# A change to a kernel

A Trainium2 kernel in raw Bass. Each change is traced through the code before it is run; then its result is given, and at the end why.

## The inputs

From the reference program:

~~~python
D_MODEL = 1024
BATCH = 1
SEQ = 512
DEPTH = 1
N_HEADS = 8
HEAD_DIM = 64
V_DIM = 2 * HEAD_DIM
ROPE_THETA = 10000.0
Q_BLOCK = 128
SSM_GROUP = 16
SSM_GROUPS = 32
SSM_WIDTH = SSM_GROUP * SSM_GROUPS
SSM_STATE = 64
DT_MIN = 0.001
DT_MAX = 0.1
D_FF = 2816
CONV_WIDTH = 3
EPS = 1e-6
QK_COLS = N_HEADS * 2 * HEAD_DIM
V_COLS = N_HEADS * V_DIM
GATE_COLS = 2 * D_MODEL
IN_COLS = 2 * QK_COLS + V_COLS + SSM_WIDTH + GATE_COLS
N_ATTN_HEADS = 8
ATTN_WIDTH = N_ATTN_HEADS * HEAD_DIM
DILATED_PATTERNS = ((128, 1), (512, 4), (2048, 16))
SPAN = 128
MAX_DILATION = 16
PAD_MULT = MAX_DILATION * SPAN
LRU_WIDTH = D_MODEL // 2
N_LRU_BLOCKS = 8
LRU_BLOCK = LRU_WIDTH // N_LRU_BLOCKS
CONV_WIDTH_2 = 4
LRU_C = 8.0
MIX_WIDTH = ATTN_WIDTH + LRU_WIDTH
IN_WIDTH = 3 * ATTN_WIDTH + 2 * LRU_WIDTH
D_FF_2 = 4 * D_MODEL
NORM_EPS = 1e-6
_drawn_inputs = setup_inputs
def setup_inputs(seed=0):
    out = dict(first_inputs(seed))
    for name, value in second_inputs(seed + 1).items():
        if name != "x":
            out[name + "_2"] = value
    return out
def setup_inputs(seed=0):
    import zlib
    import numpy as np
    out = dict(_drawn_inputs(seed))
    spreads = {}
    factors = {'q_norm_gain': 4.401,
     'k_norm_gain': 5.575,
     'lambda_q1': 64.0,
     'subln_gain': 3.762,
     'ssm_a_re': 64.0,
     'ssm_a_im': 32.296,
     'ssm_log_dt': 34.336,
     'ssm_b_re': 45.744,
     'ssm_b_im': 46.008,
     'ssm_c_re': 45.88,
     'ssm_c_im': 45.752,
     'b_glu': 49.986,
     'norm2_gain': 3.644,
     'conv_b': 3.052,
     'b_rgate_2': 64.0,
     'b_igate_2': 64.0,
     'mix_norm_pre_2': 7.285,
     'mix_norm_post_2': 8.0,
     'mlp_norm_pre_2': 8.0,
     'mlp_norm_post_2': 8.0,
     'conv_b_2': 8.0}
    for name, (base, spread) in spreads.items():
        noise = np.random.default_rng([zlib.crc32(name.encode()), seed]).standard_normal(out[name].shape)
        drawn = base * np.exp(spread * noise) if base else spread * noise
        out[name] = __import__('jax').numpy.asarray(drawn.astype(out[name].dtype))
    for name, factor in factors.items():
        out[name] = (out[name] * factor).astype(out[name].dtype)
    return out
~~~

## The kernel

This version passes the check below. Parts that the changes do not touch are left out, as marked.

~~~python
from contextlib import ExitStack
import concourse.bass as bass
from concourse import mybir
P = 128
T = 512
D = 1024
KT = D // P
HEADS = 8
QB = T // P
FF1 = 2816 // P
FF2 = 4096 // P
SSM_T = 512 // P
LANE_T = 2048 // P
PAIRS = 4
LRU_T = 512 // P
CHUNK = 8
STEP = 8
NCH = T // STEP
GRP = 16
EPS = 1e-6
LAM_INIT = 0.8 - 0.6
TWO_PI = 6.283185307179586
RING = 4
BIG = 12582912.0
# ... lines 25 to 27 left out
ALU = mybir.AluOpType
ACT = mybir.ActivationFunctionType
AX = mybir.AxisListType
C_ID, C_ONES, C_BLK, C_ROT, C_MULT, C_EPS, C_EPS64, C_HPI = 0, 128, 256, 384, 512, 1024, 1025, 1026
N_CONST = 1028
M_ID, M_TRI, M_UNI = 0, 128, 256
N_MASK = 256 + 512
PARAMS = {}
# ... lines 36 to 42 left out
N_PARAM = _at
def chunks_of(tiles):
    return [(a, min(a + CHUNK, tiles)) for a in range(0, tiles, CHUNK)]
def ffn_order(tiles):
    n = len(chunks_of(tiles))
    out = [("up", 0)]
    for c in range(1, n):
        out += [("up", c), ("down", c - 1)]
    return out + [("down", n - 1)]
GATES_FIRST, GATES_LAST = (8, 9, 10, 11, 12, 13, 14, 15, 0, 1, 2, 3), (4, 5, 6, 7)
# ... lines 53 to 72 left out
UNITS = unit_order()
UNIT = {name: n for n, name in enumerate(UNITS)}
TILE = {}
TILES_AFTER = []
_o = 0
for _n in UNITS:
    if _n[0] in ("glu", "ssm"):
        TILE[(_n[0], 2 * _n[1])] = _o
        TILE[(_n[0], 2 * _n[1] + 1)] = _o + 1
        _o += 2
    else:
        TILE[_n] = _o
        _o += 1
    TILES_AFTER.append(_o)
SPLIT = {}
_o = 0
for _n, _w in (("norm1", 8), ("g", 4), ("s", 4), ("o", 8), ("mix", 8), ("norm2", 8), ("act", FF1),
               ("norm3", 8), ("rec", 4), ("norm4", 8), ("act2", FF2)):
    SPLIT[_n] = _o
    _o += _w
GR_AT = [[], [0], [1], [], [2, 3]]
SRC = {}
_o = 0
for _n, _w in (("norm1", 8), ("s", 4), ("mix", 8), ("norm2", 8), ("act", FF1), ("norm3", 8), ("rec", 4),
               ("act2", FF2)):
    SRC[_n] = _o
    _o += _w
(L_DT, L_Z, L_TH, L_N, L_R, L_MAG, L_TANH, L_S, L_C, L_SIN, L_CM1, L_COS, L_NR, L_NI, L_CR, L_CI,
 L_T1, L_T2, L_T3, L_C2, L_S2, L_C4, L_S4, L_M8) = range(24)
PI_1, PI_2, PI_3 = 6.28125, 0.0019350051879882812, 3.0199159795074593e-07
def aux_order():
    x, y, s = [("stat", 1), "lam", "kt"], [], []
    for name in ("bt", ("er", 0), ("er", 1), "e", ("y", 0), ("y", 1), "yt"):
        s += [(name, 0), (name, 1)]
    for h in range(HEADS + 2):
        g = h - 1
        if 0 <= g < HEADS:
            x.append(("vt", g))
            s += [("s", g, 0), ("s", g, 1)]
        if h >= 2:
            y.append(("pv", h - 2))
        if 0 <= g < HEADS:
            s += [("t", g, 0), ("t", g, 1)]
        if h < HEADS:
            x.append(("ssq_k", h))
        if h >= 2:
            y.append(("ssq_o", h - 2))
        if 0 <= g < HEADS:
            s += [("s", g, 2), ("s", g, 3)]
        if h < HEADS:
            x.append(("ssq_q", h))
        if 0 <= g < HEADS:
            s += [("t", g, 2), ("t", g, 3)]
    x += [("stat", 2), ("stat", 3)]
    for t in range(LRU_T):
        x.append(("rg", t))
        y.append(("ig", t))
    for j in range(PAIRS + 1):
        if j > 0:
            for i in (0, 2):
                s += [("p", j - 1, i), ("p", j - 1, i + 1), ("t2", j - 1, i), ("t2", j - 1, i + 1)]
            y.append(("pv2", j - 1))
        if j < PAIRS:
            x.append(("vt2", j))
    x += [("stat", n) for n in (4, 5, 6)]
    return x, y, s
EXPS = {name: n for n, name in enumerate(u for u in aux_order()[2] if u[0] in ("s", "p"))}
XUSE, YUSE, SUSE = ({name: n for n, name in enumerate(names)} for names in aux_order())
def build(nc, weights, x_dram, consts, rope, masks, params, ssm_b, ssm_c, lru_w, out):
    with ExitStack() as ctx:
        def sb(name, shape, dt=F32, scope=ctx):
            return scope.enter_context(nc.sbuf_tensor(name, shape, dt))
        def sem(name):
            return ctx.enter_context(nc.semaphore(name))
# ... lines 147 to 154 left out
        hid = sb("hid", [P, KT, T])
# ... lines 156 to 164 left out
                gt = sb("gt", [P, 2, LANE_T, STEP + 1, GRP], scope=s)
                toep = sb("toep", [P, 2 * LANE_T, P], scope=s)
# ... lines 167 to 210 left out
        ra, ii = acc[:, 0:4], acc[:, 4:8]
        pr2 = acc[:, 0:4].rearrange("p (n c) t -> p n c t", c=2)
        pt2 = acc[:, 4:8].rearrange("p (n c) (b q) -> p n c b q", c=2, q=P)
        with ExitStack() as s:
            act2_hi = sb("act2_hi", [P, 2, CHUNK, T], F32R, scope=s)
            act2_lo = sb("act2_lo", [P, 2, CHUNK, T], F32R, scope=s)
            rel = sb("rel", [P, T], scope=s)
            rstd_sq = sb("rstd_sq", [P, T], scope=s)
            nrm_t = sb("nrm_t", [P, T], scope=s)
        sq_sum = rstd
        b_in = gates[:, 4:6, :].rearrange("p a t -> p (a t)").rearrange("p (s r m) -> p s r m", r=2, m=P)
        c_in = gates[:, 6:8, :]
        u_rows = pairs[:].rearrange("p a t -> p (a t)").rearrange("p (g c) -> p g c", c=NCH)
        mag_t = gates[:, 6:8, :].rearrange("p a t -> p (a t)").rearrange("p (n c) -> p n c", c=NCH)
        b_lane = hid[:, 4:6, :]
        c_eff = hid[:, 6, :].rearrange("p (r n c) -> p r n c", r=2, c=GRP)
        b_eff = hid[:, 7, :].rearrange("p (r n c) -> p r n c", r=2, c=GRP)
        turn_t = y5[:].rearrange("p a t -> p (a t)").rearrange("p (r n c) -> p r n c", r=2, c=NCH)
        e_lane = toep[:].rearrange("p (r n) m -> p r n m", r=2)
        gt_flat = gt[:].rearrange("p r n d c -> p (r n d c)")
        toep_flat = toep[:].rearrange("p g m -> p (g m)")
        e_flat = e_sb[:].rearrange("p r n m -> p (r n m)")
        vz = e_flat[:, 0:2 * LANE_T * NCH].rearrange("p (r n c) -> p r n c", r=2, c=NCH)
        v_m = e_flat[:, 2 * LANE_T * NCH:4 * LANE_T * NCH].rearrange("p (r n c) -> p r n c", r=2, c=NCH)
        y_tok = [a.rearrange("p (t s m) -> p t s m", t=2, s=STEP) for a in
                 (hid[0:NCH, 4:8, :].rearrange("p a t -> p (a t)"), e_flat[0:NCH, 0:2 * LANE_T * NCH])]
        states_t = turn_t
        kt = rstd[:].rearrange("p (s m) -> p s m", m=P)
        msk_raw = gates[:, 0:2, :].rearrange("p a t -> p (a t)")[:, 0:N_MASK]
        kq_sq = [sqr[:, 0], sqr[:, 1], nrm[:, 0]]
        u_dram = nc.dram_tensor("u_dram", (2 * LANE_T, GRP, STEP, NCH), F32).ap()
        k_dram = nc.dram_tensor("k_dram", (2 * LANE_T, GRP, P), F32).ap()
        def mix(m):
            return gates[:, 8 + m]
        def psum(name, shape):
            return ctx.enter_context(nc.psum_tensor(name, shape, F32))
        pg = [psum(f"pg{b}", [P, T]) for b in range(2)]
        px, py = psum("px", [P, T]), psum("py", [P, T])
        ps = [psum(f"ps{b}", [P, 2, T]) for b in range(2)]
        w_landed = [sem(f"w_landed{s}") for s in range(RING)]
        hi_done = sem("hi_done")
        lo_in = [sem(f"lo_in{s}") for s in range(RING)]
        tile_done = sem("tile_done")
        pg_free = [sem(f"pg_free{b}") for b in range(2)]
        px_full, px_free = sem("px_full"), sem("px_free")
        py_full, py_free = sem("py_full"), sem("py_free")
        ps_full, ps_free = sem("ps_full"), [sem(f"ps_free{b}") for b in range(2)]
        src_done, xhi_done, xlo_done = sem("src_done"), sem("xhi_done"), sem("xlo_done")
        x_landed = [sem(f"x_landed{n}") for n in range(4)]
        m_landed = sem("m_landed")
# ... lines 261 to 278 left out
        ident = cst[:, C_ID:C_ID + P]
# ... lines 280 to 284 left out
        def par(name, i=0):
            a, w = PARAMS[name]
            return prm[:, a + i:a + i + 1]
        def pars(name):
            a, w = PARAMS[name]
            return prm[:, a:a + w]
        def cc(i):
            return cst[:, i:i + 1]
        def evacuated(eng, name):
            eng.wait_ge(pg_free[TILE[name] % 2], TILE[name] // 2 + 1)
        def px_read(eng, name):
            eng.wait_ge(px_free, XUSE[name] + 1)
        def py_read(eng, name):
            eng.wait_ge(py_free, YUSE[name] + 1)
        def ps_read(eng, name):
            eng.wait_ge(ps_free[SUSE[name] % 2], SUSE[name] // 2 + 1)
        def ps_ready(eng, name):
            eng.wait_ge(ps_full, SUSE[name] + 1)
            return ps[SUSE[name] % 2]
        block = ctx.enter_context(nc.Block())
        @block.sync
        def _(sp):
            for n in range(4):
                sp.dma_start(hid[:, 2 * n:2 * n + 2], x_dram[:, 2 * n:2 * n + 2]).then_inc(x_landed[n], 16)
            def weights_to(u):
                sp.dma_start(w_raw[:, u], weights[u].rearrange("p (k m) -> p k m", k=KT)).then_inc(w_landed[u], 16)
# ... lines 311 to 319 left out
            def next_weights(u):
                sp.wait_ge(lo_in[u % RING], 16 * (u // RING))
                sp.dma_start(w_raw[:, u % RING], weights[u].rearrange("p (k m) -> p k m", k=KT))\
                    .then_inc(w_landed[u % RING], 16)
            for u in range(RING, 2 * RING):
                next_weights(u)
            for t in range(SSM_T):
                evacuated(sp, ("u", t))
                sp.dma_start(u_dram.rearrange("g i s c -> (g i) (s c)")[P * t:P * t + P], hid[:, t]).then_inc(u_out, 16)
                if t < 3:
                    next_weights(2 * RING + t)
# ... lines 331 to 336 left out
            sp.wait_ge(kt_made, 1)
            sp.dma_start(k_dram.rearrange("(s j) i m -> (j i) s m", j=STEP), kt).then_inc(k_out, 16)
            sp.wait_ge(toep_zero, 1)
            sp.wait_ge(k_out, 16)
            for r in range(STEP):
                sp.dma_start(toep[GRP * r:GRP * r + GRP, :, GRP * (STEP - 1 - r):P],
                             k_dram[:, :, 0:GRP * (r + 1)].rearrange("g i m -> i g m")).then_inc(k_in, 16)
            def weights_range(first, end):
                inner, outer = -(-first // RING), end // RING
                for u in range(first, inner * RING):
                    next_weights(u)
                with sp.Fori(inner, outer) as r:
                    for s in range(RING):
                        sp.wait_ge(lo_in[s], r * 16)
                        sp.dma_start(w_raw[:, s], weights[r * RING + s].rearrange("p (k m) -> p k m", k=KT))\
                            .then_inc(w_landed[s], 16)
                for u in range(outer * RING, end):
                    next_weights(u)
            def swap_halves(h, name, n):
                evacuated(sp, (name, h))
                if h > 0:
                    sp.wait_ge(roped, 2 * h + n - 1)
                for b in range(0, P, 64):
                    sp.dma_start(kq_rot[b:b + 32, n], kq_raw[b + 32:b + 64, n]).then_inc(swapped[n], 16)
                    sp.dma_start(kq_rot[b + 32:b + 64, n], kq_raw[b:b + 32, n]).then_inc(swapped[n], 16)
# ... lines 362 to 369 left out
            for k in range(KT):
                sp.wait_ge(fin_pool if k % 2 else fin_done, k // 2 + 1)
                sp.dma_start(out[:, k], hid[:, k]).then_inc(stored, 16)
            sp.wait_ge(stored, 16 * KT)
        @block.gpsimd
        def _(pool):
            def lo(u, s):
                pool.wait_ge(hi_done, u + 1)
                pool.dma_start(w_lo[:, s], w_raw[:, s], accum_op=ALU.add).then_inc(lo_in[s], 16)
# ... lines 379 to 381 left out
            ps_read(pool, (("er", 1), 1))
            pool.memset(toep[:], 0.0).then_inc(toep_zero, 1)
            for v in range(11, len(UNITS)):
                lo(v, v % RING)
            for m in range(1, KT, 2):
                pool.wait_ge(fin_mul, m + 1)
                pool.tensor_tensor(hid[:, m], hid[:, m], acc[:, m], ALU.add).then_inc(fin_pool, 1)
        @block.tensor
        def _(pe):
# ... lines 391 to 406 left out
            def named(name, xh, xl, **kw):
                tile(UNIT[name], TILE[name], xh, xl, **kw)
            def model(t_hi, t_lo):
                return (lambda k: t_hi[:, k]), (lambda k: t_lo[:, k])
            XH, XL = model(x_hi, x_lo)
            def x_use(name):
                if XUSE[name] > 0:
                    pe.wait_ge(px_free, XUSE[name])
            def y_use(name):
                if YUSE[name] > 0:
                    pe.wait_ge(py_free, YUSE[name])
            def s_use(name):
                n = SUSE[name]
                if n >= 2:
                    pe.wait_ge(ps_free[n % 2], n // 2)
                return ps[n % 2]
            def statistic(n):
                x_use(("stat", n))
                pe.wait_ge(sq_read, (KT - 2) * (n if n < 5 else n - 1))
                pe.matmul(px[:], ones, sq_sum[:], start=True, stop=False)
                pe.wait_ge(sq_done, KT * n)
                pe.matmul(px[:], ones, sqr[:, (KT - 1) % 2], start=False, stop=True).then_inc(px_full, 1)
            def stat5(k):
                if k == 0:
                    x_use(("stat", 5))
                pe.wait_ge(sq_done, KT * 4 + k + 1)
                pe.matmul(px[:], ones, sqr[:, k % 2], start=k == 0, stop=k == KT - 1)\
                    .then_inc(px_full if k == KT - 1 else sq5_read, 1)
# ... lines 435 to 437 left out
            pe.wait_ge(lam_dve, 1)
            pe.matmul(px[:, 0:2], ones, lam_t[:, 0:2], start=True, stop=True).then_inc(px_full, 1)
            def input_turns():
                pe.wait_ge(s_landed, 32)
                for r in range(2):
                    bank = s_use(("bt", r))
                    for t in range(SSM_T):
                        last = pe.transpose(bank[:, 0, P * t:P * t + P], b_in[:, t, r, :], ident)
                    last.then_inc(ps_full, 1)
            def flat(bank):
                return bank[:].rearrange("p a t -> p (a t)")
            def into_turns(half):
                for r in range(2):
                    bank = flat(s_use((("er", half), r)))
                    pe.wait_ge(e_made, r + 1)
                    for n in range(LANE_T // 2):
                        last = pe.transpose(bank[:, P * n:P * n + P], e_lane[:, r, LANE_T // 2 * half + n, :], ident)
                    last.then_inc(ps_full, 1)
            def chunk_inputs():
                ps_read(pe, (("er", 1), 0))
                ps_read(pe, (("er", 1), 1))
                pe.wait_ge(u_in, 16 * STEP)
                for r in range(2):
                    bank = flat(s_use(("e", r)))
                    for n in range(LANE_T):
                        for h in range(2):
                            last = pe.matmul(bank[64 * h:64 * h + 64, NCH * n:NCH * n + NCH],
                                             e_sb[:, r, n, 64 * h:64 * h + 64], u_rows[:, 2 * n + h, :], start=True, stop=True)
                    last.then_inc(ps_full, 1)
            def kernels():
                x_use("kt")
                pe.wait_ge(g_made, 1)
                for t in range(SSM_T):
                    for r in range(2):
                        for q in range(4):
                            n = 4 * t + q
                            last = pe.matmul(px[32 * q:32 * q + 32, P * t:P * t + P], b_lane[:, r, 32 * n:32 * n + 32],
                                             gt[:, r, n, 0:STEP, :].rearrange("p d c -> p (d c)"), start=r == 0, stop=r == 1)
                last.then_inc(px_full, 1)
            def chunk_outputs(half):
                banks = [flat(s_use((("y", half), h))) for h in range(2)]
                pe.wait_ge(states, 1)
                pe.wait_ge(k_in, 16 * STEP)
                for n in range(LANE_T // 2):
                    m = LANE_T // 2 * half + n
                    for h in range(2):
                        pe.matmul(banks[h][0:NCH, P * n:P * n + P], u_rows[:, 2 * m + h, :], toep[:, 2 * m + h, :],
                                  start=True, stop=False)
                    for r in range(2):
                        for h in range(2):
                            rows = slice(64 * h, 64 * h + 64)
                            last = pe.matmul(banks[h][0:NCH, P * n:P * n + P], states_t[rows, r, m, :],
                                             gt[rows, r, m, 1:STEP + 1, :].rearrange("p d c -> p (d c)"),
                                             start=False, stop=r == 1)
                            if n == LANE_T // 2 - 1 and r == 1:
                                last.then_inc(ps_full, 1)
            def output_turns(half):
                bank = s_use(("yt", half))
                ps_read(pe, (("y", half), 0))
                ps_read(pe, (("y", half), 1))
                for t in range(2):
                    for step in range(STEP):
                        last = pe.transpose(bank[:, t, NCH * step:NCH * step + NCH], y_tok[half][:, t, step, :],
                                            ident[0:NCH, 0:NCH])
                last.then_inc(ps_full, 1)
            behind = {2: [lambda: into_turns(0)], 3: [lambda: into_turns(1)], 5: [chunk_inputs], 6: [kernels],
                      10: [lambda: chunk_outputs(0), lambda: chunk_outputs(1)],
                      11: [lambda: output_turns(0), lambda: output_turns(1)]}
            for t in range(SSM_T):
                named(("u", t), XH, XL, first_split=SPLIT["norm1"] if t == 0 else None)
                if t == 0:
                    input_turns()
            for n, g in enumerate(GATES_FIRST):
                named(("gate", g), XH, XL)
                for step in behind.get(n, ()):
                    step()
            def scores(h, i):
                bank, w = s_use(("s", h, i)), P * (i + 1)
                pe.wait_ge(roped, 2 * h + 2)
                for c in range(2):
                    r = slice(64 * c, 64 * c + 64)
                    pe.matmul(bank[:, c, 0:w], qq[r, h % 2, P * i:P * i + P], kk[r, h % 2, 0:w], start=True, stop=False)
                for c in range(2):
                    last = pe.matmul(bank[:, c, P * i:w], ident_b, msk[:, M_TRI:M_TRI + P], start=False, stop=True)
                last.then_inc(ps_full, 1)
            def turn(h, i):
                bank = s_use(("t", h, i))
                pe.wait_ge(combed, 4 * h + i + 1)
                for j in range(i + 1):
                    last = pe.transpose(bank[:, 0, P * j:P * j + P], pa[:, i % 2, P * j:P * j + P], ident)
                last.then_inc(ps_full, 1)
            def kq_sums(h, name, n):
                x_use(("ssq_" + name, h))
                evacuated(pe, (name, h))
                pe.matmul(px[:], block_ones, kq_sq[n], start=True, stop=True).then_inc(px_full, 1)
            def glu(m):
                tile(UNIT[("glu", m // 2)], TILE[("glu", m)], *model(g_hi, g_lo), first_split=SPLIT["g"] if m == 0 else None,
                     ks=range(4), off=4 * (m % 2))
            def ssm(n):
                for m in (2 * n, 2 * n + 1):
                    tile(UNIT[("ssm", n)], TILE[("ssm", m)], *model(s_hi, s_lo),
                         first_split=SPLIT["s"] if m == 0 else None, ks=range(4), off=4 * (m % 2))
# ... lines 540 to 548 left out
            for h in range(1, HEADS + 2):
# ... lines 550 to 586 left out
                if h >= 2:
                    y_use(("ssq_o", h - 2))
                    pe.wait_ge(o_sq, h - 1)
                    pe.matmul(py[:], ones, kq_sq[2], start=True, stop=True).then_inc(py_full, 1)
                if attends:
                    scores(g, 2)
# ... lines 593 to 600 left out
            MH, ML = model(mix_hi, mix_lo)
# ... lines 602 to 620 left out
            def lru_gate(t):
                for c, (bank, use, full, name) in enumerate(((px, x_use, px_full, "rg"), (py, y_use, py_full, "ig"))):
                    use((name, t))
                    if c == 0:
                        pe.wait_ge(xc_done, 3 * t + 3)
                        pe.wait_ge(l_landed, 16)
                    pe.matmul(bank[:], lru_b[:, c, t], xc[:, t], start=True, stop=True).then_inc(full, 1)
            for t in range(LRU_T):
                named(("xr", t), XH, XL, first_split=SPLIT["norm3"] if t == 0 else None)
                if t > 0:
                    lru_gate(t - 1)
            def scores2(j, i):
                bank, w = s_use(("p", j, i)), P * (i + 1)
                for c in range(2):
                    r = slice(64 * c, 64 * c + 64)
                    pe.matmul(bank[:, c, 0:w], qq2[r, j % 2, P * i:P * i + P], kk2[r, j % 2, 0:w], start=True, stop=False)
                for c in range(2):
                    last = pe.matmul(bank[:, c, 0:w], ident_b, msk[:, M_UNI + T - w:M_UNI + T], start=False, stop=True)
                last.then_inc(ps_full, 1)
            def turn2(j, i):
                bank = s_use(("t2", j, i))
                pe.wait_ge(combed, 4 * (HEADS + j) + i + 1)
                for c in range(2):
                    for b in range(i + 1):
                        last = pe.transpose(bank[:, c, P * b:P * b + P], pr2[:, i % 2, c, P * b:P * b + P], ident)
                last.then_inc(ps_full, 1)
            def values2(j, i):
                if i == 0:
                    y_use(("pv2", j))
                ps_read(pe, ("t2", j, i))
                for b in range(i + 1):
                    for c in range(2):
                        r = slice(64 * c, 64 * c + 64)
                        last = pe.matmul(py[r, P * i:P * i + P], vv2[:, b, r], pt2[:, i % 2, c, b, :],
                                         start=b == 0, stop=b == i)
                if i == QB - 1:
                    last.then_inc(py_full, 1)
# ... lines 658 to 699 left out
            def last_pair(k):
                if k >= 4:
                    pe.wait_ge(xlo_done, SPLIT["rec"] + k - 3)
                if k == 3:
                    py_read(pe, ("pv2", PAIRS - 1))
# ... lines 705 to 709 left out
        def _(act):
            sent = {}
            def put(ins, s):
                ins.then_inc(s, 1)
                sent[s.name] = sent.get(s.name, 0) + 1
                return sent[s.name]
            def hi(u):
                if u >= len(UNITS):
                    return
                s = u % RING
                act.wait_ge(w_landed[s], 16 * (u // RING + 1))
                if u >= RING:
                    act.wait_ge(tile_done, TILES_AFTER[u - RING])
                act.activation(w_hi[:, s], w_raw[:, s], ACT.Copy)
                put(act.activation(w_lo[:, s], w_raw[:, s], ACT.Copy, scale=-1.0), hi_done)
            def ahead(name):
                hi(UNIT[name] + RING - 1)
            def done(name):
                act.wait_ge(tile_done, TILE[name] + 1)
                return pg[TILE[name] % 2][:]
            def free(ins, name):
                ins.then_inc(pg_free[TILE[name] % 2], 1)
            def px_ready(name):
                act.wait_ge(px_full, XUSE[name] + 1)
            def py_ready(name):
                act.wait_ge(py_full, YUSE[name] + 1)
            def split_hi(group, k, dst, src):
                act.wait_ge(src_done, SRC[group] + k + 1)
                put(act.activation(dst, src, ACT.Copy), xhi_done)
            def square(n, k, src):
                if k >= 2 and n == 5:
                    act.wait_ge(sq5_read, k - 1)
                elif k >= 2:
                    act.wait_ge(sq_read, (KT - 2) * (n - 1 if n < 5 else n - 2) + max(1, k - 2))
                elif n > 1:
                    act.wait_ge(px_full, XUSE[("stat", n - 1)] + 1)
                put(act.activation(sqr[:, k % 2], src, ACT.Square), sq_done)
            def ln_and_exp():
                act.preload_act_table_set("natural_log_exp_and_others")
            def inverse_root(n, dst, power=-0.5):
                if n > 1:
                    ln_and_exp()
                px_ready(("stat", n))
                act.activation(dst[:], px[:], ACT.Ln, bias=cc(C_EPS), scale=1.0 / D).then_inc(px_free, 1)
                px_read(act, ("stat", n))
                put(act.activation(dst[:], dst[:], ACT.Exp, scale=power), rstd_ready)
# ... lines 756 to 779 left out
            for t in range(SSM_T):
                if t > 0:
                    ahead(("u", t))
                a = done(("u", t))
                free(act.activation(hid[:, t].rearrange("p (s c) -> p s c", c=NCH), a.rearrange("p (c s) -> p s c", s=STEP),
                                    ACT.Copy), ("u", t))
                if t == 0:
                    for r in range(2):
                        act.activation(b_lane[:, r], ps_ready(act, ("bt", r))[:, 0, :], ACT.Copy)\
                            .then_inc(ps_free[SUSE[("bt", r)] % 2], 1)
            def gate(g):
                ahead(("gate", g))
                free(act.activation(gates[:, g], done(("gate", g)), ACT.Sigmoid), ("gate", g))
            for n, g in enumerate(GATES_FIRST):
                gate(g)
                if n in (2, 3):
                    for r in range(2):
                        use = (("er", n - 2), r)
                        act.activation(e_sb[:, r, LANE_T // 2 * (n - 2):LANE_T // 2 * (n - 1), :].rearrange("p n m -> p (n m)"),
                                       ps_ready(act, use)[:].rearrange("p a t -> p (a t)"), ACT.Copy)\
                            .then_inc(ps_free[SUSE[use] % 2], 1)
                if n == 6:
                    px_ready("kt")
                    act.activation(rstd[:], px[:], ACT.Copy).then_inc(px_free, 1)
                if n == 10:
                    for half in range(2):
                        for h in range(2):
                            use = (("y", half), h)
                            bank = ps_ready(act, use)
                            for t in range(2):
                                ins = act.activation(
                                    y_tok[half][:, t].rearrange("p s (q h c) -> p h q s c", h=2, c=GRP)[:, h],
                                    bank[0:NCH, t, :].rearrange("p (q s c) -> p q s c", s=STEP, c=GRP), ACT.Copy)
                            ins.then_inc(ps_free[SUSE[use] % 2], 1)
                if n == 11:
                    for half in range(2):
                        use = ("yt", half)
                        bank = ps_ready(act, use)
                        for t in range(2):
                            ins = act.activation(y5[:, 2 * half + t].rearrange("p (c s) -> p s c", s=STEP),
                                                 bank[:, t].rearrange("p (s c) -> p s c", c=NCH), ACT.Gelu_apprx_tanh)
                        ins.then_inc(ps_free[SUSE[use] % 2], 1)
            ps_read(act, ("yt", 0))
            ps_read(act, ("yt", 1))
            for t in range(SSM_T):
                put(act.activation(g_hi[:, t], y5[:, t], ACT.Copy), xhi_done)
            act.dma_start(rtab[:], rope).then_inc(r_landed, 16)
            def exps(use, dst, w, i, negmax, sums):
                act.wait_ge(maxed, EXPS[use] + 1)
                bank = ps_ready(act, use)
                for c in range(2):
                    kw = {"accum_out": sums[:, i % 2, 2 + c:3 + c]} if sums is not None else {}
                    ins = act.activation(dst[:, c, 0:w], bank[:, c, 0:w], ACT.Exp, bias=negmax[:, i % 2, c:c + 1], **kw)
                    ins.then_inc(ps_free[SUSE[use] % 2] if c else act_c, 1)
            def exps1(h, i):
                if 4 * h + i >= 2:
                    act.wait_ge(combed, 4 * h + i - 1)
                exps(("s", h, i), pr[:, i % 2], P * (i + 1), i, soft, soft)
            def turned(h, i):
                w = P * (i + 1)
                bank = ps_ready(act, ("t", h, i))
                act.activation(pt[:, 0:i + 1, P * i:w], bank[:, 0, 0:w].rearrange("p (j q) -> p j q", q=P), ACT.Copy)\
                    .then_inc(ps_free[SUSE[("t", h, i)] % 2], 1)
            def kq_out(h, name, n, gain):
                a = done((name, h))
                if h > 0:
                    act.wait_ge(roped, 2 * h - 1 + n)
                act.activation(kq_sq[n], a, ACT.Square)
                free(act.activation(kq_raw[:, n], a, ACT.Copy, scale=par(gain)), (name, h))
            def head_root(use, n, eps, scale, ready):
                if use[0] == "ssq_o":
                    py_ready(use)
                    act.activation(kq_rs[:, n], py[:], ACT.Ln, bias=cc(eps), scale=scale).then_inc(py_free, 1)
                    py_read(act, use)
                else:
                    px_ready(use)
                    act.activation(kq_rs[:, n], px[:], ACT.Ln, bias=cc(eps), scale=scale).then_inc(px_free, 1)
                    px_read(act, use)
                put(act.activation(kq_rs[:, n], kq_rs[:, n], ACT.Exp, scale=-0.5), ready)
            def glu(m):
                if m % 2 == 0:
                    ahead(("glu", m // 2))
                a = done(("glu", m))
                free(act.activation(hid[:, m], a, ACT.Sigmoid, bias=par("b_glu", m)), ("glu", m))
            def late_gate(g):
                ahead(("gate", g))
                free(act.activation(gates[:, g], done(("gate", g)), ACT.Copy), ("gate", g))
# ... lines 867 to 881 left out
            for h in range(1, HEADS + 2):
# ... lines 883 to 889 left out
                if attends:
                    px_ready(("vt", g))
                    act.activation(vv[:, g % 2], px[:].rearrange("p (j d) -> p j d", d=P), ACT.Copy).then_inc(px_free, 1)
                    exps1(g, 0)
                    exps1(g, 1)
# ... lines 895 to 898 left out
                if h >= 2:
                    py_ready(("pv", h - 2))
                    put(act.activation(kq_sq[2], py[:], ACT.Square), o_sq)
                    act.activation(hid[:, h - 2], py[:], ACT.Copy).then_inc(py_free, 1)
                if h < HEADS:
                    ahead(("q", h))
# ... lines 905 to 930 left out
            for m in range(KT):
                ahead(("attn", m))
                if m == 2:
                    act.wait_ge(xlo_done, SPLIT["o"] + KT)
                    act.dma_start(hid[:], x_dram).then_inc(x2_landed, 16)
                split_hi("mix", m, mix_hi[:, m], mix(m))
            for m in range(KT):
# ... lines 938 to 973 left out
            def lru_gate(t):
                px_ready(("rg", t))
                act.activation(ra[:, t], px[:], ACT.Sigmoid, bias=par("b_r", t)).then_inc(px_free, 1)
                py_ready(("ig", t))
                act.activation(ii[:, t], py[:], ACT.Sigmoid, bias=par("b_i", t)).then_inc(py_free, 1)
# ... lines 979 to 985 left out
            def turned2(j, i):
                w = P * (i + 1)
                bank = ps_ready(act, ("t2", j, i))
                act.activation(pt2[:, i % 2, :, 0:i + 1, :], bank[:, :, 0:w].rearrange("p c (b q) -> p c b q", q=P), ACT.Copy)\
                    .then_inc(ps_free[SUSE[("t2", j, i)] % 2], 1)
            def exps2(j, i):
                n = 4 * j + i
                if n >= 2:
                    ps_ready(act, ("t2", (n - 2) // 4, (n - 2) % 4))
                exps(("p", j, i), pr2[:, i % 2], P * (i + 1), i, soft2, None)
            for j in range(PAIRS + 1):
# ... lines 997 to 1032 left out
                if j < PAIRS:
                    px_ready(("vt2", j))
                    act.activation(vv2[:], px[:].rearrange("p (b d) -> p b d", d=P), ACT.Copy).then_inc(px_free, 1)
            for m in range(KT):
                ahead(("out2", m))
# ... lines 1038 to 1073 left out
        def _(dve):
            sent = {}
            def put(ins, s):
                ins.then_inc(s, 1)
                sent[s.name] = sent.get(s.name, 0) + 1
                dve.wait_ge(s, sent[s.name])
            def link(ins):
                put(ins, dve_c)
            def done(name):
                dve.wait_ge(tile_done, TILE[name] + 1)
                return pg[TILE[name] % 2][:]
            def free(ins, name):
                ins.then_inc(pg_free[TILE[name] % 2], 1)
                evacuated(dve, name)
            def tt_(out_, a, b, op=ALU.mult):
                return dve.tensor_tensor(out_, a, b, op)
            def stt(out_, a, s, b, op0=ALU.mult, op1=ALU.mult):
                return dve.scalar_tensor_tensor(out_, a, s, b, op0, op1)
            def ts(out_, a, s1, op0, s2=None, op1=ALU.bypass):
                return dve.tensor_scalar(out_, a, s1, s2, op0, op1)
            def split_lo(n, dst, src, hi_):
                dve.wait_ge(xhi_done, n + 1)
                put(tt_(dst, src, hi_.bitcast(F32), ALU.subtract), xlo_done)
            def root_ready(n):
                dve.wait_ge(rstd_ready, n)
            def add_squares(n, k):
                if 1 <= k < KT - 1:
                    dve.wait_ge(sq_done, KT * (n - 1) + k + 1)
                    put(tt_(sq_sum[:], sqr[:, 0] if k == 1 else sq_sum[:], sqr[:, k % 2], ALU.add), sq_read)
            def scaled(group, m, gain, last=KT - 1):
                put(ts(nrm[:, m % 2], hid[:, m], par(gain, m), ALU.mult), src_done)
                for k in ([m - 1] if m > 0 else []) + ([m] if m == last else []):
                    split_lo(SPLIT[group] + k, x_lo[:, k], nrm[:, k % 2], x_hi[:, k])
# ... lines 1107 to 1120 left out
            def L(i):
                return lane[:, i]
# ... lines 1123 to 1157 left out
            def times(dst, t0, a, b, c, d, op):
                tt_(dst, a, b)
                link(tt_(t0, c, d))
                return tt_(dst, dst, t0, op)
            def square_of(c, n, qc, qn):
                tt_(L(qc), L(c), L(c))
                tt_(L(L_T3), L(n), L(n))
                link(tt_(L(qn), L(c), L(n)))
                tt_(L(qc), L(qc), L(L_T3), ALU.subtract)
                link(ts(L(qn), L(qn), 2.0, ALU.mult))
# ... lines 1168 to 1173 left out
                def top(i):
                    return pw[:, i, n:n + 1, :].broadcast_to([P, n, LANE_T])
# ... lines 1176 to 1184 left out
            def powers(i, d):
                return pw[:, i, 0:d].rearrange("p d (n o) -> p n d o", o=1).broadcast_to([P, LANE_T, d, GRP])
            def spread(a, d):
                return a.rearrange("p n (o c) -> p n o c", o=1).broadcast_to([P, LANE_T, d, GRP])
            def narrow(wide):
                return wide.rearrange("p r (n h c) -> p r n h c", h=2, c=GRP)
# ... lines 1191 to 1205 left out
            def scalar(i):
                return lane[:, i, :].rearrange("p (n o) -> p n o", o=1).broadcast_to([P, LANE_T, GRP])
# ... lines 1208 to 1238 left out
                def at_n(i):
                    return lane[:, i, :].rearrange("p (t o) -> p t o", o=1).broadcast_to([P, LANE_T, n])
# ... lines 1241 to 1263 left out
            def lanes(bank):
                return bank[:].rearrange("p a t -> p (a t)").rearrange("p (n c) -> p n c", c=NCH)
# ... lines 1266 to 1268 left out
            tt_(vz[:, 0], in_re, co)
            tt_(v_m[:, 1], in_re, si).then_inc(ps_free[0], 1)
            tt_(vz[:, 1], in_im, co)
            tt_(v_m[:, 0], in_im, si).then_inc(ps_free[1], 1)
            ps_read(dve, ("e", 0))
            ps_read(dve, ("e", 1))
# ... lines 1275 to 1310 left out
            for m in range(SSM_T):
                split_lo(SPLIT["s"] + m, s_lo[:, m], y5[:, m], s_hi[:, m])
            def maximum(use, w, i, s):
                bank = ps_ready(dve, use)
                put(dve.tensor_reduce(s[:, i % 2, 0:2], bank[:, :, 0:w], AX.X, ALU.max, negate=True), maxed)
            def combine(h, i):
                w, s = P * (i + 1), soft[:, i % 2]
                ps_read(dve, ("s", h, i))
                link(dve.reciprocal(s[:, 4:6], s[:, 2:4]))
                link(ts(s[:, 5:6], s[:, 5:6], lam_t[:, 5:6], ALU.mult))
                link(ts(pr[:, i % 2, 1, 0:w], pr[:, i % 2, 1, 0:w], s[:, 5:6], ALU.mult))
                n = 4 * h + i
                if n >= 2:
                    ps_ready(dve, ("t", (n - 2) // 4, (n - 2) % 4))
                put(stt(pa[:, i % 2, 0:w], pr[:, i % 2, 0, 0:w], s[:, 4:5], pr[:, i % 2, 1, 0:w], ALU.mult, ALU.add), combed)
            def turned(h, i):
                w = P * (i + 1)
                bank = ps_ready(dve, ("t", h, i))
                dve.tensor_copy(pt[:, 0:i + 1, P * i:w], bank[:, 0, 0:w].rearrange("p (j q) -> p j q", q=P))\
                    .then_inc(ps_free[SUSE[("t", h, i)] % 2], 1)
                ps_read(dve, ("t", h, i))
            def rope_step(h, name, n, ready, dst):
                evacuated(dve, (name, h))
                tt_(rope_a[:], kq_raw[:, n], rtab[:, 0])
                dve.wait_ge(swapped[n], 64 * (h + 1))
                link(tt_(kq_rot[:, n], kq_rot[:, n], rtab[:, 1]))
                link(tt_(rope_a[:], rope_a[:], kq_rot[:, n], ALU.add))
                dve.wait_ge(ready, h + 1)
                put(tt_(dst[:, h % 2], rope_a[:], kq_rs[:, n]), roped)
            def ssm_out(n):
                for m in (2 * n, 2 * n + 1):
                    free(tt_(mix(m), done(("ssm", m)), gates[:, 8 + m]), ("ssm", m))
# ... lines 1343 to 1392 left out
            def taps(i, n):
                col, t = (i, FF1 + i)[n], cnv[:, i % 2, n]
                dve.wait_ge(cnv_act, 2 * i + n + 1)
                link(stt(t[:, 1:T], cu[:, n, 0:T - 1], par("cw", 44 + col), t[:, 1:T], ALU.mult, ALU.add))
                put(stt(t[:, 2:T], cu[:, n, 0:T - 2], par("cw", col), t[:, 2:T], ALU.mult, ALU.add), cnv_done)
            def product(i):
                dve.wait_ge(silu_done, i + 1)
                put(tt_(hsrc[:, i % 2], cnv[:, i % 2, 0], cnv[:, i % 2, 1]), src_done)
# ... lines 1401 to 1434 left out
            def lru_factor(t):
                dve.wait_ge(la_done, t + 1)
                link(tt_(nrm[:, t % 2], ra[:, t], ra[:, t]))
                put(stt(tt[:, t], nrm[:, t % 2], 1.0, tt[:, t], ALU.add, ALU.mult), tt_dve)
                py_read(dve, ("ig", t))
                link(tt_(ii[:, t], ii[:, t], xc[:, t]))
            def recurrence(t):
                dve.wait_ge(tt_act, t + 1)
                link(tt_(ii[:, t], ii[:, t], tt[:, t]))
                put(dve.tensor_tensor_scan(xc[:, t], ra[:, t], ii[:, t], 0.0, ALU.mult, ALU.add), lru_h)
# ... lines 1445 to 1455 left out
            def combine2(j, i):
                w, s = P * (i + 1), soft2[:, i % 2]
                ps_read(dve, ("p", j, i))
                for c in range(2):
                    link(dve.tensor_tensor_reduce(pr2[:, i % 2, c, 0:w], pr2[:, i % 2, c, 0:w], mult[:, T - w:T], 1.0, 0.0,
                                                  ALU.mult, ALU.add, s[:, 2 + c:3 + c]))
                link(dve.reciprocal(s[:, 4:6], s[:, 2:4]))
                ts(pr2[:, i % 2, 0, 0:w], pr2[:, i % 2, 0, 0:w], s[:, 4:5], ALU.mult)
                put(ts(pr2[:, i % 2, 1, 0:w], pr2[:, i % 2, 1, 0:w], s[:, 5:6], ALU.mult), combed)
            def turned2(j, i):
                w = P * (i + 1)
                bank = ps_ready(dve, ("t2", j, i))
                dve.tensor_copy(pt2[:, i % 2, :, 0:i + 1, :], bank[:, :, 0:w].rearrange("p c (b q) -> p c b q", q=P))\
                    .then_inc(ps_free[SUSE[("t2", j, i)] % 2], 1)
                ps_read(dve, ("t2", j, i))
            def gr_out(t):
                free(tt_(sqr[:, t % 2], done(("gr", t)), rstd[:]), ("gr", t))
# ... lines 1473 to 1540 left out
    def tiles(w, m):
        return w[:, m * P:(m + 1) * P].reshape(-1, P, P).transpose(1, 0, 2)
# ... lines 1543 to 1563 left out
def _constants():
# ... lines 1565 to 1585 left out
    rope = np.stack([np.tile(np.cos(ang.astype(np.float64)), (4, 1)), np.tile(np.sin(ang.astype(np.float64)), (4, 1))], axis=1)
    return c, m, rope.astype(np.float32)
def _parameters(i):
    import numpy as np
    def cols(a):
        return np.asarray(a).reshape(-1, P).T
    def lanes(a):
        return np.asarray(a).reshape(LANE_T, P).T
# ... lines 1594 to 1596 left out
    parts = {
# ... lines 1598 to 1600 left out
        "qg": cols(np.tile(i["q_norm_gain"][0], 2)), "kg": cols(np.tile(i["k_norm_gain"][0], 2)),
# ... lines 1602 to 1625 left out
def kernel(**inputs):
# ... lines 1627 to 1637 left out
    args = [nc.dram_tensor(n, a.shape, mybir.dt.from_np(a.dtype), kind="ExternalInput").ap() for n, a in arrays.items()]
    args.append(nc.dram_tensor("out", (P, KT, T), F32, kind="ExternalOutput").ap())
# ... lines 1640 to 1643 left out
~~~

## The check

Each version is built for the chip and then run in the instruction-level simulator with its race detector on. The run must end, and the outputs must be finite and agree with the reference within bounds. A version can fail by a data race, a semaphore race, a deadlock, NaN or inf, wrong values, a read of memory that it has not written, or a refusal by the build. The simulator fills memory that was never written with NaN and refuses most reads of bytes that still belong to an earlier tile. The race detector takes semaphore waits and drains, with what follows from them, as order. Queue order serves between TensorE's matmuls and transposes, except in the row-tile case below; on another engine it does not order a compute instruction's write after an earlier compute instruction's read, whatever the distance. It also counts as data races, when nothing orders them, two engines on one PSUM bank and 32-partition quadrant, reads included; two matmuls from different row tiles of one tiling mode into one bank and quadrant; and two Pool instructions in which different Q7 cores both read or both write the same 16 partitions, the cores being counted from each operand's start partition. A wait on an engine's compute instruction covers its earlier compute instructions. Most reads of SBUF or PSUM bytes last written under another tensor's name are refused, padding included.

## Change 1, to the kernel above

~~~diff
--- before.py
+++ after.py
@@ -102,7 +102,7 @@
 PI_1, PI_2, PI_3 = 6.28125, 0.0019350051879882812, 3.0199159795074593e-07
 def aux_order():
     x, y, s = [("stat", 1), "lam", "kt"], [], []
-    for name in ("bt", ("er", 0), ("er", 1), "e", ("y", 0), ("y", 1), "yt"):
+    for name in ("bt", ("er", 0), ("er", 1), "e", "y", "yt"):
         s += [(name, 0), (name, 1)]
     for h in range(HEADS + 2):
         g = h - 1
@@ -233,7 +233,7 @@
         vz = e_flat[:, 0:2 * LANE_T * NCH].rearrange("p (r n c) -> p r n c", r=2, c=NCH)
         v_m = e_flat[:, 2 * LANE_T * NCH:4 * LANE_T * NCH].rearrange("p (r n c) -> p r n c", r=2, c=NCH)
         y_tok = [a.rearrange("p (t s m) -> p t s m", t=2, s=STEP) for a in
-                 (hid[0:NCH, 4:8, :].rearrange("p a t -> p (a t)"), e_flat[0:NCH, 0:2 * LANE_T * NCH])]
+                 (hid[:, 4:6, :].rearrange("p a t -> p (a t)"), hid[:, 6:8, :].rearrange("p a t -> p (a t)"))]
         states_t = turn_t
         kt = rstd[:].rearrange("p (s m) -> p s m", m=P)
         msk_raw = gates[:, 0:2, :].rearrange("p a t -> p (a t)")[:, 0:N_MASK]
@@ -475,30 +475,35 @@
                                              gt[:, r, n, 0:STEP, :].rearrange("p d c -> p (d c)"), start=r == 0, stop=r == 1)
                 last.then_inc(px_full, 1)
             def chunk_outputs(half):
-                banks = [flat(s_use((("y", half), h))) for h in range(2)]
+                bank = flat(s_use(("y", half)))
                 pe.wait_ge(states, 1)
                 pe.wait_ge(k_in, 16 * STEP)
-                for n in range(LANE_T // 2):
-                    m = LANE_T // 2 * half + n
-                    for h in range(2):
-                        pe.matmul(banks[h][0:NCH, P * n:P * n + P], u_rows[:, 2 * m + h, :], toep[:, 2 * m + h, :],
-                                  start=True, stop=False)
-                    for r in range(2):
-                        for h in range(2):
-                            rows = slice(64 * h, 64 * h + 64)
-                            last = pe.matmul(banks[h][0:NCH, P * n:P * n + P], states_t[rows, r, m, :],
-                                             gt[rows, r, m, 1:STEP + 1, :].rearrange("p d c -> p (d c)"),
-                                             start=False, stop=r == 1)
-                            if n == LANE_T // 2 - 1 and r == 1:
-                                last.then_inc(ps_full, 1)
+                for t in range(2):
+                    for w in range(4):
+                        ends = []
+                        for side in range(2):
+                            q, h = 2 * side + w // 2, w % 2 if side == 0 else 1 - w % 2
+                            ends.append((slice(64 * side, 64 * side + 64), 4 * (2 * half + t) + q, h,
+                                         T * t + P * (2 * (w // 2) + h)))
+                        for cols, m, h, at in ends:
+                            pe.matmul(bank[cols, at:at + P], u_rows[:, 2 * m + h, :], toep[:, 2 * m + h, :],
+                                      start=True, stop=False)
+                        for r in range(2):
+                            for cols, m, h, at in ends:
+                                rows = slice(64 * h, 64 * h + 64)
+                                last = pe.matmul(bank[cols, at:at + P], states_t[rows, r, m, :],
+                                                 gt[rows, r, m, 1:STEP + 1, :].rearrange("p d c -> p (d c)"),
+                                                 start=False, stop=r == 1)
+                last.then_inc(ps_full, 1)
             def output_turns(half):
                 bank = s_use(("yt", half))
-                ps_read(pe, (("y", half), 0))
-                ps_read(pe, (("y", half), 1))
+                ps_read(pe, ("y", half))
                 for t in range(2):
                     for step in range(STEP):
-                        last = pe.transpose(bank[:, t, NCH * step:NCH * step + NCH], y_tok[half][:, t, step, :],
-                                            ident[0:NCH, 0:NCH])
+                        for side in range(2):
+                            rows = slice(64 * side, 64 * side + 64)
+                            last = pe.matmul(bank[rows, t, NCH * step:NCH * step + NCH], y_tok[half][rows, t, step, :],
+                                             ident[rows, rows], start=True, stop=True)
                 last.then_inc(ps_full, 1)
             behind = {2: [lambda: into_turns(0)], 3: [lambda: into_turns(1)], 5: [chunk_inputs], 6: [kernels],
                       10: [lambda: chunk_outputs(0), lambda: chunk_outputs(1)],
@@ -803,14 +808,12 @@
                     act.activation(rstd[:], px[:], ACT.Copy).then_inc(px_free, 1)
                 if n == 10:
                     for half in range(2):
-                        for h in range(2):
-                            use = (("y", half), h)
-                            bank = ps_ready(act, use)
-                            for t in range(2):
-                                ins = act.activation(
-                                    y_tok[half][:, t].rearrange("p s (q h c) -> p h q s c", h=2, c=GRP)[:, h],
-                                    bank[0:NCH, t, :].rearrange("p (q s c) -> p q s c", s=STEP, c=GRP), ACT.Copy)
-                            ins.then_inc(ps_free[SUSE[use] % 2], 1)
+                        use = ("y", half)
+                        bank = ps_ready(act, use)
+                        for t in range(2):
+                            ins = act.activation(y_tok[half][:, t].rearrange("p s (w c) -> p w s c", c=GRP),
+                                                 bank[:, t, :].rearrange("p (w s c) -> p w s c", s=STEP, c=GRP), ACT.Copy)
+                        ins.then_inc(ps_free[SUSE[use] % 2], 1)
                 if n == 11:
                     for half in range(2):
                         use = ("yt", half)
~~~

### Trace

1. The hunks, in order.
   - `aux_order`: four bank uses `(("y",half),h)` become two, `("y",0)` and `("y",1)`. This shifts `SUSE`, and so the `ps_full` and `ps_free` values.
   - `y_tok`: half 0 moves from `hid[0:NCH,4:8]` to `hid[:,4:6]`. Half 1 moves from a part of `e_sb` to `hid[:,6:8]`.
   - `chunk_outputs`: one `ps` tensor per half, with output partitions 0-63 and 64-127 and a new matmul order.
   - `output_turns`: 128-column transposes become pairs of 64x64 matmuls with `ident[rows, rows]`.
   - ACT evacuation at `n == 10`: two instructions per half, over all 128 partitions.

2. Use numbers. The new list is bt 0,1; er 2-5; e 6,7; y 8,9; yt 10,11; heads from 12. It was y 8-11, yt 12,13, heads from 14. Two uses are removed, so every later parity stays. The literal `ps_free[0]` and `ps_free[1]` for e still match 6 and 7. Later waits are computed from `SUSE`, and `EXPS` filters on "s" and "p" only, so it is unchanged.

3. Semaphore values. `s_use(("y",0))`: n=8 waits `ps_free[0]` >= 4, given by bt0, er, er and e0. `("y",1)`: n=9 waits `ps_free[1]` >= 4.
   - Each `chunk_outputs` ends with one `last.then_inc(ps_full, 1)`, so the counts are 9 and 10, which ACT's `ps_ready` expects.
   - ACT increments once per half, on the t=1 instruction: `ps_free[0]`=5, `ps_free[1]`=5. `output_turns(0)` waits `ps_free[0]` >= 5 twice over; `output_turns(1)` waits `ps_free[1]` >= 5.
   - yt brings `ps_full` to 11 and 12. PE issues y0, y1, yt0, yt1, with a gate tile between; ACT consumes in that order. No cycle appears.

4. Indices of `chunk_outputs`. The old lane was m = 8*half+n at column 128n, so n = 4t+q. The new lane is m = 4*(2*half+t)+q, the same set.
   - First trip, half 0, t 0, w 0: side 0 has q=0, h=0, at=0; side 1 has q=2, h=1, at=128.
   - w=1: side 0 has q=0, h=1, at=128; side 1 has q=2, h=0, at=0.
   - Middle trip, w=2: side 0 has q=1, h=0, at=256; side 1 has q=3, h=1, at=384.
   - Last, half 1, t 1, w 3: side 0 has q=1, h=1, at=512+384; side 1 has q=3, h=0, at=512+256, m=15.
   Each side fills blocks 0..3 of each 2 KiB bank once, so all 128 partitions and 1024 columns are written. Each `at:at+P` stays inside bank t.

5. Channel order. Block 2*(q%2)+h on side q//2 should be channel 64*side+16*block+c, which equals 32q+16h+c. The old `(q h c)` layout gave 32q+16h+c. ACT maps `(w s c)` to `p s (w c)`, so the inner m is 16w+c, 64 wide; 2*8*64 = 1024 matches two `hid` slices. `output_turns` takes K = 64 chunks of a side, M = 64 channels, and writes partitions 64*side onward at columns 64*step. The unchanged Gelu reader sees partition = channel, column = (s c). The values agree.

6. Does the second `start=True` destroy an open group? Side 0 and side 1 are open together in one bank. The Trainium skill's PSUM page says the zero region is the bank times the quadrants written, and that groups in different quadrants are independent. Side 0 clears quadrants 0-1, side 1 clears 2-3. Within a side, the group at w is finished (r=1) before w+1 starts, and cleared bits leave data in place. Accumulation is sound.

7. Row tiles. Are two different row tiles writing one bank and quadrant?
   - Inside one w, the states matmuls are tile (64h, 0) and (64(1-h), 64), in different quadrants. r=0 and r=1 of one side share a tile.
   - Across w the row flips: w=0 side 0 uses row tile 0, w=1 side 0 uses row tile 64, both into bank t, quadrants 0-1. This is the sharp case.
   - Between them stand the w=1 `start=True` matmuls, with K = 128 from `u_rows` and `toep`. They are in another tiling mode and occupy both row halves. The earlier tile shares rows with them and they share rows with the later one, so queue order holds along w=0 tile, full-row matmul, w=1 tile. The check names different row tiles of one mode with nothing ordering them; here a full-row matmul into the same bytes or bank separates each flip.
   - The change of t moves to another bank; the change of half moves to another tensor.
   Closed by `pe.matmul(bank[cols, at:at+P], u_rows[:, 2 * m + h, :], ...)` at the top of every w.

8. `output_turns` tiles: side 0 is (0,0), side 1 is (64,64), always separate quadrants, and each quadrant sees only one row tile. Earlier writes of these banks by other row tiles are ordered through `ps_free`, on which `s_use` waits. Operands start at equal partitions (0 or 64) in SBUF. All are plain fp32 matmuls; a product with 1.0 and sums of zeros retain the value, with every input finite.

9. New `hid` bytes. `hid[:,4:6]` is `b_lane`, `hid[:,6]` is `c_eff`, `hid[:,7]` is `b_eff`. Could someone still read partitions 64-127 when ACT writes them?
   - The PE reader of `b_lane` is `kernels`, queued at n=6, before the matmul whose `ps_full` ACT awaits; a wait covers earlier instructions.
   - DVE's reads for `gt` precede `g_made`. PE waits on it in `kernels` before `chunk_outputs`, and ACT's wait on `ps_full` carries that order.
   - The `u_dram` stores read `hid[:, 0:4]` only.
   - Some DVE lines on `c_eff` and `b_eff` are left out. The old half-0 write already replaced partitions 0-63 of all four slices at this point, and the operands printed span all partitions.

10. After the reads. Sigmoid of `glu` later writes `hid[:, m]`; ACT first passes `ps_ready` for both yt halves, which covers PE's reads of both buffers. Half 0 and half 1 are disjoint, so the two ACT writers do not meet. All of `hid[:,4:8]` is written under the name `hid` before PE reads it. `e_sb` loses a writer and a reader together, so nothing there is left unwritten.

11. PSUM exclusion: ACT reads `ps[0]` while PE fills `ps[1]`, different banks; PE returns to `ps[0]` only at yt after `ps_free[0]` = 5. The wait on the final matmul covers both sides, since matmuls complete in program order by the Trainium skill's TensorE page.

12. Operand legality: the ACT pattern is [128, 4, 8, 16] on both sides, fp32. Matmul N is 128 or 64, at row and column starts 0 or 64, which the tiling allows. No SBUF or PSUM is added.

13. Weighing: no step ends in a fault. The riskiest access is the row-tile flip between successive w into one bank and quadrant, closed by the full-row `start=True` matmul between. A stricter row-tile rule would give a data race there. The forecast is a pass.

Verdict before the run: it passes the check (chance of passing: 77 in 100).

### Result

The version failed with a data race.

~~~text
PsumBankConflict: PSUM bank conflict (core 0): PE WRITE(ps0) and the earlier PE WRITE(ps0) both use PSUM bank 4, partitions 0-31, and nothing orders them: the earlier instruction is PE instruction #504 and engine PE is only synchronized with PE instructions through #451. PSUM collision: two Tensor Engine matmuls from different row tiles (stationary operands at SBUF partitions 0 and 64, tiling mode 64x64) write the same PSUM bank quadrant (partitions 0-63 and 0-63) without ordering. The PE array runs different row tiles of one tiling mode concurrently; on trn2 this is NRT error 1004 (PSUM_COLLISION) at 4 or more fp32 columns per matmul and silently wrong sums at 1-2 columns.
Prior Instruction I-1376 :  PE Matmult out=[dt.float32@ps0_set:[[1024, 64], [1, 128]]] in=[dt.float32@gt_set+2320:[[4608, 64], [1, 128]], dt.float32@y5_set+1024:[[2048, 64], [1, 64]]] start_tensor_calc=False stop_tensor_calc=True tile_size=(64, 64) tile_position=(0, 0) 
Current Instruction I-1380 :  PE Matmult out=[dt.float32@ps0_set+128:[[1024, 64], [1, 128]]] in=[dt.float32@gt_set+294928:[[4608, 64], [1, 128]], dt.float32@y5_set+131072:[[2048, 64], [1, 64]]] start_tensor_calc=False stop_tensor_calc=False tile_size=(64, 64) tile_position=(64, 0) 
~~~

## Trying a fix

Step 7 named the pair but closed it wrongly. The prior instruction is half 0, t 0, w 0, side 0, r 1: rows 0-63, ps0 column 0, tile (0, 0). The current one is w 1, side 0, r 0: rows 64-127, ps0 column 128, tile (64, 0). Both write partitions 0-63 of one bank. The full-row `start=True` matmul between them belongs to another mode and supplies no order that the check counts. The column `T * t + P * (2 * (w // 2) + h)` set this off: it picks the bank by `t`, so both values of `h` meet there, on both sides. The old `banks[h]` kept them apart. A repair can give each bank and quadrant one row tile in the states matmuls. Choosing the bank by `h` does so without waits, and ACT must follow the layout.

~~~diff
--- before.py
+++ after.py
@@ -485,5 +485,5 @@
                             q, h = 2 * side + w // 2, w % 2 if side == 0 else 1 - w % 2
                             ends.append((slice(64 * side, 64 * side + 64), 4 * (2 * half + t) + q, h,
-                                         T * t + P * (2 * (w // 2) + h)))
+                                         T * h + P * (2 * t + w // 2)))
                         for cols, m, h, at in ends:
                             pe.matmul(bank[cols, at:at + P], u_rows[:, 2 * m + h, :], toep[:, 2 * m + h, :],
@@ -811,7 +811,10 @@
                         use = ("y", half)
                         bank = ps_ready(act, use)
-                        for t in range(2):
-                            ins = act.activation(y_tok[half][:, t].rearrange("p s (w c) -> p w s c", c=GRP),
-                                                 bank[:, t, :].rearrange("p (w s c) -> p w s c", s=STEP, c=GRP), ACT.Copy)
+                        for h in range(2):
+                            for t in range(2):
+                                ins = act.activation(
+                                    y_tok[half][:, t].rearrange("p s (q h c) -> p h q s c", h=2, c=GRP)[:, h],
+                                    bank[:, h, 2 * P * t:2 * P * t + 2 * P].rearrange("p (q s c) -> p q s c", s=STEP, c=GRP),
+                                    ACT.Copy)
                         ins.then_inc(ps_free[SUSE[use] % 2], 1)
                 if n == 11:
~~~

Bank `h` now sees only row tile 64h in the states matmuls, on both sides. Its four blocks 2t + w//2 fill 512 columns once, and each bank and side has one open group at a time. ACT puts q, h and c at 32q + 16h + c as before, with four copies per half and one increment on the last. The semaphore counts stay. The remaining risk is a hidden conflict in `output_turns` or on the new `hid` bytes, which looks small. Chance of passing: 88 in 100.

The patched version passed the check.

The pass confirms that the conflict is gone and that the column order and the ACT copies agree; the patched version was not run on a chip. The patch cures the fault by placement and adds no wait. It gives up the change's two ACT copies per half: there are four again, each over 128 partitions and 256 elements per partition.

## Why change 1 failed

The deciding rule comes from the check's text: queue order serves between TensorE's matmuls and transposes, except in the row-tile case, and two matmuls from different row tiles of one tiling mode into one bank and quadrant count as a data race when nothing orders them. Before the change, `banks[h]` tied each row tile of the state products to its own `ps` tensor.

The Trainium skill's PSUM page measures such collisions on trn2 (error 1004 from 4 fp32 columns per matmul; here 128). That the full-row matmuls issued in between supply no order is how the check judges the pair; whether they hold it apart on a chip was not tried.

The trace in hindsight. Step 7 found the exact pair and then closed it on "a full-row matmul into the same bytes or bank separates each flip". That exemption was assumed: the check's text excepts row tiles from queue order without allowing for an instruction of another mode between them, and the TensorE page's program order of matmuls does not create one.

The failing version's loop has no semaphore wait inside it; the three waits stand before `for t in range(2)`. That alone showed the two state products unordered under the stated rule. Comparing with the removed `banks[h][0:NCH, ...]`, where the bank followed h, would have shown that a protection was being dropped.

Step 11's completion in program order is stated by the page but does not settle bank sharing. The counts in steps 3 to 5 recount correctly. Step 13 named the right risk and outcome as an alternative, then forecast against it.

To carry over. When matmuls on 32-row or 64-row operands are repacked into shared PSUM banks, list for each bank and quadrant every row tile of that mode that writes it; writes from two row tiles need a wait or a drain to order them, and a full-row matmul in the queue does not count as either for this check.
